# A change to a kernel

A Trainium2 kernel in raw Bass. Each change is traced through the code before it is run; then its result is given, and at the end why.

## The inputs

From the reference program:

~~~python
D_MODEL = 1024
BATCH = 1
SEQ = 512
DEPTH = 1
D_MIX = D_MODEL
M_HEADS = 4
M_DH = D_MODEL // 8
M_WIDTH = M_HEADS * M_DH
CONV_W = 4
CHUNK = 64
A_HEADS = 8
A_DH = D_MODEL // 16
A_WIDTH = A_HEADS * A_DH
IDX_HEADS = 8
IDX_DH = 64
TOPK_MAX = 256
Q_BLOCK = 128
P_HEADS = 8
N_KEYS = 128
N_EXPERTS = N_KEYS * N_KEYS
P_DK = 128
P_TOPK = 16
P_TOK_BLOCK = 128
EPS = 1e-6
_COL_SIZES = (M_WIDTH, M_WIDTH, M_WIDTH, M_WIDTH, M_HEADS, M_HEADS,
              A_WIDTH, A_DH, A_DH, IDX_HEADS * IDX_DH, IDX_DH, IDX_HEADS)
D_IN = 4 * M_WIDTH + 2 * M_HEADS + A_WIDTH + 2 * A_DH + IDX_HEADS * IDX_DH + IDX_DH + IDX_HEADS
F_GATE_OFFSET = 4 * M_WIDTH + M_HEADS
kernel_name = "hymba_mlstm_dsa_peer_block"
_drawn_inputs = setup_inputs
def setup_inputs(seed: int = 0) -> dict:
    key = jax.random.key(seed)
    ks = jax.random.split(key, 20)
    f32 = jnp.float32
    D = D_MODEL
    nrm = lambda k, s: jax.random.normal(k, s, f32)
    x = nrm(ks[0], (BATCH, SEQ, D))
    c = nrm(ks[1], (BATCH, D))
    w_ada = nrm(ks[2], (DEPTH, D, 6 * D)) * (0.5 * D ** -0.5)
    b_ada = nrm(ks[3], (DEPTH, 6 * D)) * 0.02
    norm1_g = 1.0 + 0.02 * nrm(ks[4], (DEPTH, D))
    w_in = nrm(ks[5], (DEPTH, D, D_IN)) * D ** -0.5
    f_bias = jnp.linspace(3.0, 6.0, M_HEADS, dtype=f32)
    b_in = (0.02 * nrm(ks[6], (DEPTH, D_IN))).at[:, F_GATE_OFFSET:F_GATE_OFFSET + M_HEADS].add(f_bias)
    conv_qk = nrm(ks[7], (DEPTH, CONV_W, 2 * M_WIDTH)) * CONV_W ** -0.5
    out_norm_m = 1.0 + 0.02 * nrm(ks[8], (DEPTH, M_WIDTH))
    out_norm_a = 1.0 + 0.02 * nrm(ks[9], (DEPTH, A_WIDTH))
    w_out = nrm(ks[10], (DEPTH, D_MIX, D)) * D_MIX ** -0.5
    norm2_g = 1.0 + 0.02 * nrm(ks[11], (DEPTH, D))
    w_peer_q = nrm(ks[12], (DEPTH, D, P_HEADS * P_DK)) * D ** -0.5
    peer_sub_keys = nrm(ks[13], (DEPTH, P_HEADS, 2, N_KEYS, P_DK // 2)) * (P_DK // 2) ** -0.5
    peer_u = nrm(ks[14], (DEPTH, N_EXPERTS, D)) * D ** -0.5
    peer_v = nrm(ks[15], (DEPTH, N_EXPERTS, D)) * P_HEADS ** -0.5
    final_g = 1.0 + 0.02 * nrm(ks[16], (D,))
    return {"x": x, "c": c, "w_ada": w_ada, "b_ada": b_ada, "norm1_g": norm1_g,
            "w_in": w_in, "b_in": b_in, "conv_qk": conv_qk, "out_norm_m": out_norm_m,
            "out_norm_a": out_norm_a, "w_out": w_out, "norm2_g": norm2_g,
            "w_peer_q": w_peer_q, "peer_sub_keys": peer_sub_keys, "peer_u": peer_u,
            "peer_v": peer_v, "final_g": final_g}
def setup_inputs(seed=0):
    import zlib
    import numpy as np
    out = dict(_drawn_inputs(seed))
    spreads = {}
    factors = {'norm1_g': 4.634,
     'out_norm_m': 79.053,
     'out_norm_a': 49.317,
     'norm2_g': 25.204,
     'final_g': 26.175}
    for name, (base, spread) in spreads.items():
        noise = np.random.default_rng([zlib.crc32(name.encode()), seed]).standard_normal(out[name].shape)
        drawn = base * np.exp(spread * noise) if base else spread * noise
        out[name] = __import__('jax').numpy.asarray(drawn.astype(out[name].dtype))
    for name, factor in factors.items():
        out[name] = (out[name] * factor).astype(out[name].dtype)
    return out
~~~

## The kernel

This version passes the check below. Parts that the changes do not touch are left out, as marked.

~~~python
import concourse.bass as bass
from concourse import mybir
from contextlib import ExitStack
D = 1024
T = 512
P = 128
KB = D // P
NT = T // P
CONV_W = 4
M_HEADS, M_DH = 4, 128
A_HEADS, A_DH = 8, 64
IDX_HEADS = 8
N_SEL = 128
P_HEADS, N_KEYS, P_TOPK = 8, 128, 16
EPS = 1e-6
Z_IQ, Z_IK, Z_MISC, Z_MQ, Z_MK, Z_AQ, Z_AK, Z_MV, Z_MO = 0, 4, 5, 6, 10, 14, 18, 19, 23
Z_TILES = 27
Z_HEAD = 6
ADA_HEAD, ADA_CHUNKS = 8, 24
MISC_MI, MISC_IW, MISC_MF, MISC_AV = 0, 8, 32, 64
C_C, C_BADA, C_N1, C_BIN, C_CONV = 0, 8, 56, 64, 91
C_OUTN, C_N2, C_FG, C_END = 123, 131, 139, 147
GROUPS = 4
GI = N_KEYS // GROUPS
UNIT = 512
RAW_SLOTS, SPLIT_SLOTS = 4, 2
ZU, OU, QU, EU = 2 * Z_TILES, 2 * KB, 2 * KB, 2 * GI
UNITS = ZU + OU + QU + 2 * GROUPS * EU
GT = 8
NEG, TAKEN = -1e30, -3e30
def stream_order():
    order = [("z", 0, ZU), ("o", 0, OU), ("q", 0, QU), ("u", 0, EU), ("u", 1, EU)]
    for g in range(GROUPS - 2):
        order += [("v", g, EU), ("u", g + 2, EU)]
    order += [("v", GROUPS - 2, EU), ("v", GROUPS - 1, EU)]
    first, at = {}, 0
    for name, g, n in order:
        first[name, g] = at
        at += n
    return order, first
class Steps:
    def __init__(self, eng, sem):
        self.eng, self.sem, self.n, self.turn, self.skipped = eng, sem, 0, None, 0
    def did(self, ins):
        ins.then_inc(self.sem, 1)
        self.n += 1
    def settle(self, back=0):
        n = self.n - back
        self.eng.wait_ge(self.sem, n if self.turn is None else self.turn + (n - self.skipped))
    def do(self, ins):
        self.did(ins)
        self.settle()
    def loop(self, start, end, per):
        return _StepLoop(self, start, end, per)
class Rounds(Steps):
    def turn_over(self):
        self.settle()
        self.eng.sem_clear(self.sem)
        self.n = 0
class _StepLoop:
    def __init__(self, steps, start, end, per):
        self.s, self.start, self.end, self.per = steps, start, end, per
    def __enter__(self):
        self.ctx = self.s.eng.Fori(self.start, self.end)
        i = self.ctx.__enter__()
        self.before = self.s.n
        self.s.turn, self.s.skipped = i * self.per, self.start * self.per
        return i
    def __exit__(self, *error):
        assert error[0] or self.s.n - self.before == self.per, (self.s.n - self.before, self.per)
        self.s.turn = None
        self.s.n = self.before + self.per * (self.end - self.start)
        return self.ctx.__exit__(*error)
def build_layer(nc, x_t, cols_in, wada_in, stream_in, keys_in, out):
    fp32, fp32r, u32, bf16 = mybir.dt.float32, mybir.dt.float32r, mybir.dt.uint32, mybir.dt.bfloat16
    ALU, ACT, AX = mybir.AluOpType, mybir.ActivationFunctionType, mybir.AxisListType
    ds = bass.ds
    ORDER, FIRST = stream_order()
    x2_dram = nc.dram_tensor("x2_dram", [P, KB, T], fp32, kind="Internal").ap()
    part_dram = nc.dram_tensor("part_dram", [GROUPS - 1, KB, P, T], fp32, kind="Internal").ap()
    BASE = 16512
    def at(name, shape, offset, dt=fp32):
        size = 2 if dt == bf16 else 4
        for n in shape[1:]:
            size *= n
        assert BASE + offset + size <= 229344, (name, offset, size)
        return nc.alloc_sbuf_tensor_at(name, shape, dt, offset=BASE + offset)
    coef = at("coef", [P, 2 * GI, T], 0)
    A0 = 4 * 2 * GI * T
    hs_hi = at("hs_hi", [P, KB, T], A0, fp32r)
    hs_lo = at("hs_lo", [P, KB, T], A0 + 16384, fp32r)
# ... lines 92 to 110 left out
    ones = at("ones", [P, P], C0 + 1376)
    ident = at("ident", [P, P], C0 + 1888)
    silu_c = at("silu_c", [P, KB], C0 + 2400)
    key_rep = at("key_rep", [P, N_KEYS, GT], C0 + 2432, bf16)
    def fa(name, shape, offset, dt=fp32):
        return at(name, shape, 4 * offset, dt)
    def fb(name, shape, offset, dt=fp32):
        return at(name, shape, B0 + 4 * offset, dt)
    x = fa("x", [P, KB, T], 0)
    z = fa("z", [P, Z_TILES, T], 4096)
    ada_w0 = fa("ada_w0", [P, ADA_HEAD, KB, 256], 16384)
    ada_w = fa("ada_w", [P, 3, KB, 256], 17920)
    qk = fa("qk", [P, 2 * M_HEADS, T], 24064)
    mask = fa("mask", [P, 1280], 28160)
    score = fa("score", [P, 1152], 29440)
# ... lines 126 to 131 left out
    ada_acc = fb("ada_acc", [P, 2, 256], 6200)
# ... lines 133 to 142 left out
    h_tmp = fa("h_tmp", [P, KB, T], 4096)
    rstd = fa("rstd", [P, T], 4096 + T * KB)
# ... lines 145 to 150 left out
    R_LF, R_B, R_W, R_MX, R_M = range(5)
# ... lines 152 to 169 left out
    bank = [nc.alloc_psum_tensor(f"bank{i}", [P, 512], fp32) for i in range(8)]
    ctx = ExitStack()
    with ctx:
        names = {}
        def S(name):
            if name not in names:
                names[name] = ctx.enter_context(nc.semaphore(name))
            return names[name]
        raw_ready = [S(f"raw_ready{i}") for i in range(RAW_SLOTS)]
        block = ctx.enter_context(nc.Block())
        tile_bank = bank[0:2]
        gate_bank = bank[2:4]
        sum_bank = bank[4:8]
        ADA_BESIDE = list(range(1, 7)) + list(range(8, 14)) + list(range(Z_TILES - 4, Z_TILES))
        V_TR = Z_MV + 3
        TILE0 = {("z", 0): 0, ("o", 0): Z_TILES, ("q", 0): Z_TILES + KB}
        for g in range(GROUPS):
            TILE0["u", g] = Z_TILES + 2 * KB + g * GI
        @block.sync
        def _(sp):
            sp.wait_ge(S("x_in"), 16)
            for c in range(ADA_HEAD):
                sp.dma_start(ada_w0[:, c, :, :], wada_in[c]).then_inc(S(f"ada_head{c}"), 16)
            for n in range(RAW_SLOTS):
                sp.dma_start(raw[:, n, :], stream_in[n]).then_inc(raw_ready[n], 16)
            def refill(n, slot):
                sp.wait_ge(S("w_split"), n - (RAW_SLOTS - 1))
                src = stream_in[n] if isinstance(n, int) else stream_in[ds(n, 1), :, :].rearrange("a p f -> (a p) f")
                sp.dma_start(raw[:, slot, :], src).then_inc(raw_ready[slot], 16)
            def refills(first, end):
                turns = (end - first) // RAW_SLOTS
                if turns:
                    with sp.Fori(0, turns) as i:
                        for s in range(RAW_SLOTS):
                            refill(i * RAW_SLOTS + (first + s), (first + s) % RAW_SLOTS)
                for n in range(first + turns * RAW_SLOTS, end):
                    refill(n, n % RAW_SLOTS)
# ... lines 207 to 228 left out
        def coef_lows(eng, own, subtract, g, other=None, halfway=(), beside=None):
            first, buf = FIRST["v", g], (g % 2) * GI
            def clow(k, s, i1):
                eng.wait_ge(S(f"c_high{g}"), k + 1)
                src = coef[:, i1, :] if isinstance(i1, int) else coef[:, ds(i1, 1), :]
                subtract(c_lo[:, s % SPLIT_SLOTS, :], src, c_hi[:, s % SPLIT_SLOTS, :].bitcast(fp32), ALU.subtract
                         ).then_inc(S(f"c_split{g}"), 1)
# ... lines 236 to 259 left out
        def _(pool):
# ... lines 261 to 271 left out
                                      pattern=[[-1, M_HEADS], [0, P]], channel_multiplier=1))
            pool.sem_inc(S("consts"), 1)
            def norm_low(n):
                for k in range(KB):
                    pool.wait_ge(S("h_high"), KB * n + k + 1)
                    pool.tensor_tensor(hs_lo[:, k, :], h_tmp[:, k, :], hs_hi[:, k, :].bitcast(fp32), ALU.subtract
                                       ).then_inc(S("h_low"), 1)
            def low(n, slot):
                pool.wait_ge(S("w_high"), n + 1)
                pool.tensor_tensor(w_lo[:, slot % SPLIT_SLOTS, :], raw[:, slot % RAW_SLOTS, :],
                                   w_hi[:, slot % SPLIT_SLOTS, :].bitcast(fp32), ALU.subtract).then_inc(S("w_split"), 1)
            def lows(first, count):
                with pool.Fori(0, count // 4) as i:
                    for u in range(4):
                        low(i * 4 + (first + u), first + u)
                for n in range(first + count // 4 * 4, first + count):
                    low(n, n)
            norm_low(0)
            own.do(pool.memset(mask[:, 0:P], 0.0))
            pool.affine_select(out=mask[:, 0:P], in_=mask[:, 0:P], compare_op=ALU.is_ge, fill=NEG, base=0,
                               pattern=[[-1, P]], channel_multiplier=1).then_inc(S("mask0"), 1)
            lows(0, ZU + 2)
            for h in range(M_HEADS):
                pool.wait_ge(S("decay_exp"), h + 1)
                off = 0
                for j in range(NT):
# ... lines 298 to 302 left out
            for k in range(KB):
                src = z[:, Z_MO + k, :] if k < 4 else z[:, Z_IQ + k - 4, :]
                pool.wait_ge(S("cat_high"), k + 1)
                pool.tensor_tensor(hs_lo[:, k, :], src, hs_hi[:, k, :].bitcast(fp32), ALU.subtract
                                   ).then_inc(S("cat_low"), 1)
            lows(ZU + 2, OU)
            norm_low(1)
# ... lines 310 to 323 left out
        def _(act):
            own = Steps(act, S("act_own"))
            A = act.activation
            act.dma_start(cols[:, :], cols_in).then_inc(S("cols_in"), 16)
            act.dma_start(x[:, :, :], x_t).then_inc(S("x_in"), 16)
            def ada_load(c):
                act.wait_ge(S("ada_summed"), max(c - 2, ADA_HEAD))
                act.dma_start(ada_w[:, c % 3, :, :], wada_in[c]).then_inc(S(f"ada_in{c % 3}"), 16)
            act.wait_ge(S("cols_in"), 16)
            A(silu_c[:, :], cols[:, C_C:C_C + KB], ACT.Silu).then_inc(S("c_silu"), 1)
            act.wait_ge(S("x_in"), 16)
            for k in range(KB):
                A(sq[:, k, :], x[:, k, :], ACT.Square).then_inc(S("x_sq"), 1)
            act.sem_inc(S("tile_out"), 2)
            def high_at(i, slot, free=True):
                if free:
                    act.wait_ge(S("unit_done"), i * 4 + (slot - 1) if i is not None else slot - 1)
                full = 16 * (slot // RAW_SLOTS + 1)
                act.wait_ge(raw_ready[slot % RAW_SLOTS], i * 16 + full if i is not None else full)
                A(w_hi[:, slot % SPLIT_SLOTS, :], raw[:, slot % RAW_SLOTS, :], ACT.Copy).then_inc(S("w_high"), 1)
            def norm_high(n):
                act.wait_ge(S("mean_ready"), n + 1)
                A(rstd[:, :], rstd[:, :], ACT.Sqrt).then_inc(S("root_ready"), 1)
                for k in range(KB):
                    act.wait_ge(S("h_ready"), KB * n + k + 1)
                    A(hs_hi[:, k, :], h_tmp[:, k, :], ACT.Copy).then_inc(S("h_high"), 1)
            norm_high(0)
            high_at(None, 0, False)
            high_at(None, 1, False)
            def z_out(t, bankno):
                act.wait_ge(S("unit_done"), t * 2 + 2)
                dst = z[:, t, :] if isinstance(t, int) else z[:, ds(t, 1), :]
                b = cols[:, C_BIN + t:C_BIN + t + 1] if isinstance(t, int) else cols[:, ds(t + C_BIN, 1)]
                A(dst, tile_bank[bankno][:, :], ACT.Identity, bias=b).then_inc(S("tile_out"), 1)
            act.wait_ge(S("h_low"), KB)
            for c in range(ADA_HEAD, ADA_HEAD + 3):
                ada_load(c)
            idx_tiles = [t for t in range(1, NT) for h in range(IDX_HEADS)]
# ... lines 362 to 406 left out
            for t in range(NT):
                w = (t + 1) * P
                for h in range(A_HEADS):
# ... lines 410 to 413 left out
                    A(prob_t[:, n % 2, 0:t + 1, :], bank[6 + n % 2][:, 0:w].rearrange("p (s q) -> p s q", q=P),
                      ACT.Copy).then_inc(S("pt_ready"), 1)
                    n += 1
                act.wait_ge(S("att_mean"), t + 1)
                A(o_rs[:, :], o_rs[:, :], ACT.Sqrt).then_inc(S("att_root"), 1)
            for k in range(KB):
# ... lines 420 to 422 left out
                else:
                    act.wait_ge(S("cat_a"), NT)
                A(hs_hi[:, k, :], src, ACT.Copy).then_inc(S("cat_high"), 1)
            act.dma_start(keys[:, :, :], keys_in).then_inc(S("keys_in"), 16)
            def highs(first, count):
                with act.Fori(0, count // 4) as i:
                    for u in range(4):
                        high_at(i, first + u)
            highs(ZU + 2, OU)
            for k in range(KB):
                act.wait_ge(S("tile_out"), TILE0["o", 0] + k + 3)
                A(sq[:, k, :], x[:, k, :], ACT.Square).then_inc(S("x_sq"), 1)
            act.dma_start(x2_dram, x[:, :, :]).then_inc(S("x2_saved"), 16)
            norm_high(1)
            def q_tiles():
                with act.Fori(0, KB // 2) as i:
                    for j in range(2):
                        u = ZU + OU + 2 + 2 * j
                        high_at(i, u)
                        high_at(i, u + 1)
                        t = i * 2 + j
                        act.wait_ge(S("unit_done"), t * 2 + (FIRST["q", 0] + 2))
                        A(q_t[:, ds(t, 1), :], tile_bank[(TILE0["q", 0] + j) % 2][:, :], ACT.Copy
                          ).then_inc(S("tile_out"), 1)
            act.wait_ge(S("h_low"), 2 * KB)
            q_tiles()
            for k in range(NT * P_HEADS // 2):
                act.wait_ge(S("keys_dot"), k + 1)
                t, h = k // 4, 2 * (k % 4)
                A(s12[:, t * P_HEADS + h:t * P_HEADS + h + 2, :, :], bank[4 + k % 2][:, :].rearrange(
                    "p (h a e) -> p h a e", h=2, a=2), ACT.Copy).then_inc(S("s_ready"), 1)
            def u_tiles(g, base=0, count=GI // 2):
                with act.Fori(0, count) as i:
                    for j in range(2):
                        u = FIRST["u", g] + 2 + 2 * j
                        high_at(i, u)
                        high_at(i, u + 1)
                        act.wait_ge(S("unit_done"), i * 4 + (u + 0))
                        A(coef[:, ds(i * 2 + ((g % 2) * GI + j), 1), :], tile_bank[(TILE0["u", g] + j) % 2][:, :],
                          ACT.Gelu).then_inc(S("tile_out"), 1)
            def soft_gates():
                for t in range(NT):
                    act.wait_ge(S("top_shift"), t + 1)
                    A(top[:, t * 8:(t + 1) * 8, :], top[:, t * 8:(t + 1) * 8, :], ACT.Exp).then_inc(S("top_exp"), 1)
                for k in range(3):
                    act.wait_ge(S("slot_tr"), k + 1)
                    dst = (slot_i1, slot_i2, slot_gf)[k]
                    A(dst[:, :], bank[4 + k][:, :], ACT.Copy).then_inc(S("slot_out"), 1)
# ... lines 471 to 473 left out
                def chigh(slot, i1):
                    src = coef[:, i1, :] if isinstance(i1, int) else coef[:, ds(i1, 1), :]
                    A(c_hi[:, slot % SPLIT_SLOTS, :], src, ACT.Copy).then_inc(S(f"c_high{g}"), 1)
# ... lines 477 to 513 left out
        def _(dve):
            own = Steps(dve, S("dve_own"))
            rnd = Rounds(dve, S("dve_round"))
            V = nc.vector
            dve.sem_inc(S("gated"), 2)
            def mean(n, src_bank, rstd=rstd):
                dve.wait_ge(S("sq_sum"), n + 1)
                V.tensor_scalar(rstd[:, :], src_bank[:, :], 1.0 / D, EPS, ALU.mult, ALU.add
                                ).then_inc(S("mean_ready"), 1)
                dve.wait_ge(S("root_ready"), n + 1)
                own.do(V.reciprocal(rstd[:, :], rstd[:, :]))
            def scaled():
                for k in range(KB):
                    own.did(V.tensor_tensor(h_tmp[:, k, :], x[:, k, :], rstd[:, :], ALU.mult))
                own.settle()
            def normed(amp, shift):
                for k in range(KB):
                    V.tensor_scalar(h_tmp[:, k, :], h_tmp[:, k, :], amp[:, k:k + 1], ada[:, shift + k:shift + k + 1],
                                    ALU.mult, ALU.add).then_inc(S("h_ready"), 1)
            def ada_sums(chunks):
                srcs = []
                for c in chunks:
                    if c < ADA_HEAD:
                        dve.wait_ge(S(f"ada_head{c}"), 16)
                        srcs.append(ada_w0[:, c, :, :])
                    else:
                        loads = c // 3 - (ADA_HEAD + (c - ADA_HEAD) % 3) // 3 + 1
                        dve.wait_ge(S(f"ada_in{c % 3}"), 16 * loads)
                        srcs.append(ada_w[:, c % 3, :, :])
                    if c >= 2:
                        dve.wait_ge(S("ada_used"), c - 1)
                for k in range(KB):
                    for c, w in zip(chunks, srcs):
                        acc = ada_acc[:, c % 2, :]
                        if k == 0:
                            ins = V.tensor_scalar(acc, w[:, k, :], silu_c[:, k:k + 1], None, ALU.mult)
                        else:
                            own.settle(0 if k == KB - 1 and c == chunks[-1] else len(chunks) - 1)
                            ins = V.scalar_tensor_tensor(out=acc, in0=w[:, k, :], scalar=silu_c[:, k:k + 1], in1=acc,
                                                         op0=ALU.mult, op1=ALU.add)
                        if k < KB - 1:
                            own.did(ins)
                        else:
                            ins.then_inc(S("ada_summed"), 1)
            dve.wait_ge(S("c_silu"), 1)
            dve.wait_ge(S("cols_in"), 16)
            for c in range(0, ADA_HEAD, 2):
                ada_sums((c, c + 1))
                if c == 2:
                    mean(0, bank[3])
                    dve.wait_ge(S("x_in"), 16)
                    scaled()
            dve.wait_ge(S("cols_in"), 16)
            dve.wait_ge(S("ada_used"), ADA_HEAD)
            own.do(V.tensor_tensor(ada[:, 0:16], bank[2][:, 0:16], cols[:, C_BADA:C_BADA + 16], ALU.add))
            own.do(V.scalar_tensor_tensor(out=amp1[:, :], in0=ada[:, 8:16], scalar=1.0, in1=cols[:, C_N1:C_N1 + 8],
                                          op0=ALU.add, op1=ALU.mult))
            normed(amp1, 0)
            dve.wait_ge(S("consts"), 1)
            dve.wait_ge(S("mask0"), 1)
            for c in range(ADA_HEAD, ADA_HEAD + 6):
                ada_sums((c,))
            def conv_tile(c):
                dve.wait_ge(S("tile_out"), Z_MQ + c + 3)
                src, dst = z[:, Z_MQ + c, :], qk[:, c, :]
                tap = lambda j: cols[:, C_CONV + 4 * c + j:C_CONV + 4 * c + j + 1]
                own.do(V.tensor_scalar(dst, src, tap(CONV_W - 1), None, ALU.mult))
                for back in range(1, CONV_W):
                    ins = V.scalar_tensor_tensor(out=dst[:, back:T], in0=src[:, 0:T - back],
                                                 scalar=tap(CONV_W - 1 - back), in1=dst[:, back:T],
                                                 op0=ALU.mult, op1=ALU.add)
                    if back < CONV_W - 1:
                        own.do(ins)
                ins.then_inc(S("conv"), 1)
            def weights(t, h):
                return misc_t[:, t, MISC_IW + h:MISC_IW + h + 1]
            n, at_score = 0, 0
            for t in range(1, NT):
                w = (t + 1) * P
                dst = score[:, at_score:at_score + w]
                for h in range(IDX_HEADS):
# ... lines 595 to 603 left out
                    n += 1
                    if n % 4 == 0:
                        conv_tile(n // 4 - 1)
                        ada_sums((ADA_HEAD + 5 + n // 4,))
                dve.wait_ge(S("idx_added"), n)
                own.do(V.tensor_scalar(dst, dst, 64.0 ** -0.5 * IDX_HEADS ** -0.5, None, ALU.mult))
                own.did(V.tensor_tensor(dst[:, t * P:w], dst[:, t * P:w], mask[:, 0:P], ALU.add))
# ... lines 611 to 624 left out
                            ).then_inc(S("mask_ready"), 1)
            for c in range(len(spans) * IDX_HEADS // 4, 2 * M_HEADS):
                conv_tile(c)
            for c in range(ADA_CHUNKS - 4, ADA_CHUNKS):
                ada_sums((c,))
            dve.wait_ge(S("soft_f"), 1)
            R = lambda k: rows[0:4, k, :]
            own.do(V.scalar_tensor_tensor(out=R(R_LF), in0=z[32:36, Z_MISC, :], scalar=0.0, in1=rows[32:36, 2, :],
# ... lines 633 to 635 left out
            own.do(V.tensor_tensor(R(R_W), z[0:4, Z_MISC, :], R(R_B), ALU.subtract))
            own.do(V.tensor_tensor_scan(out=R(R_MX), data0=R(R_W), data1=R(R_W), initial=0.0, op0=ALU.max, op1=ALU.max))
            V.tensor_tensor(R(R_M), R(R_B), R(R_MX), ALU.add).then_inc(S("rows_ready"), 1)
            dve.wait_ge(S("ada_used"), ADA_CHUNKS)
            V.tensor_tensor(ada[:, 16:48], bank[2][:, 16:48], cols[:, C_BADA + 16:C_BADA + 48], ALU.add
                            ).then_inc(S("ada_ready"), 1)
            dve.wait_ge(S("ada_ready"), 1)
            own.do(V.scalar_tensor_tensor(out=amp2[:, :], in0=ada[:, 32:40], scalar=1.0, in1=cols[:, C_N2:C_N2 + 8],
                                          op0=ALU.add, op1=ALU.mult))
            dve.wait_ge(S("idx_dot"), len(spans) * IDX_HEADS)
            V.memset(v_aug[:, :, :, M_DH:M_DH + 1], 1.0).then_inc(S("v_ones"), 1)
            n = 0
# ... lines 648 to 697 left out
            for t in range(NT):
# ... lines 699 to 709 left out
                    def finish(m, head):
                        dve.wait_ge(S("o_dot"), m + 1)
                        own.do(V.reciprocal(s_sum[:, m % 2:m % 2 + 1], s_sum[:, m % 2:m % 2 + 1]))
                        V.tensor_scalar(att[:, head, :], bank[2 + m % 2][:, 0:A_DH], s_sum[:, m % 2:m % 2 + 1], None,
                                        ALU.mult).then_inc(S("o_out"), 1)
# ... lines 715 to 720 left out
                own.do(V.reduce_sum(o_rs[:, :], att2[:, :, :], AX.X))
                V.tensor_scalar(o_rs[:, :], o_rs[:, :], 1.0 / A_DH, EPS, ALU.mult, ALU.add).then_inc(S("att_mean"), 1)
                dve.wait_ge(S("att_root"), t + 1)
                own.do(V.reciprocal(o_rs[:, :], o_rs[:, :]))
# ... lines 725 to 736 left out
                                       ).then_inc(S("tile_out"), 1)
            dve.wait_ge(S("tile_out"), TILE0["o", 0] + KB + 2)
            mean(1, bank[3])
            scaled()
            normed(amp2, 24)
            dve.wait_ge(S("s_ready"), NT * P_HEADS // 2)
            H = P_HEADS
            for t in range(NT):
                sl = slice(t * H, (t + 1) * H)
# ... lines 746 to 805 left out
            def one_hots(g, i, par):
                if g or not isinstance(i, int):
                    dve.wait_ge(S("rows_used"), i + (g * (T // GT) - 1))
                keys_of = lambda table, n: table[:, ds(i * GT, GT)].unsqueeze(1).broadcast_to([P, n, GT])
                own.did(V.tensor_tensor(eq1[:, par, :, :], key_rep[:, g * GI:(g + 1) * GI, :], keys_of(slot_i1, GI),
                                        ALU.is_equal))
                V.tensor_tensor(rows2[:, par, :, :], key_rep[:, :, :], keys_of(slot_i2, N_KEYS), ALU.is_equal
                                ).then_inc(S("rows2_ready"), 1)
                own.settle()
                V.tensor_tensor(rows1[:, par, :, :, :], eq1[:, par, :, :].unsqueeze(1).broadcast_to([P, 3, GI, GT]),
                                slot_g[:, :, ds(i * GT, GT)].unsqueeze(2).broadcast_to([P, 3, GI, GT]), ALU.mult
                                ).then_inc(S("rows1_ready"), 1)
            def apply_gates(g, i, par):
                buf = (g % 2) * GI
                dve.wait_ge(S("rows_used"), i + (g * (T // GT) + 1))
                c = coef[:, buf:buf + GI, ds(i * GT, GT)]
                V.tensor_tensor(c, c, gate_bank[par][:, 0:GT * GI].rearrange("p (n e) -> p e n", n=GT), ALU.mult
                                ).then_inc(S("gated"), 1)
# ... lines 824 to 841 left out
            def sums_out(g, half, ds_=range(4)):
                dve.wait_ge(S("unit_done"), FIRST["v", g] + (half + 1) * GI)
                for d in ds_:
                    k = half * 4 + d
                    if g < GROUPS - 1:
                        if half:
                            dve.wait_ge(S(f"part_saved{d}"), 16 * (2 * g + 1))
                        V.tensor_copy(y_stage[g][:, d, :], sum_bank[d][:, :]).then_inc(S("y_out"), 1)
                    else:
                        V.scalar_tensor_tensor(out=part[:, 3, k, :], in0=sum_bank[d][:, :],
                                               scalar=ada[:, 40 + k:41 + k], in1=part[:, 3, k, :],
                                               op0=ALU.mult, op1=ALU.add).then_inc(S("sums_added"), 1)
            def v_phase(g):
                coef_lows(dve, own, V.tensor_tensor, g, None, (lambda: sums_out(g, 0, range(1)),
                                                          lambda: sums_out(g, 0, range(1, 4))))
                sums_out(g, 1)
# ... lines 858 to 876 left out
            def first_half_out():
                dve.wait_ge(S("x2_back"), 16 * KB)
                sums_out(GROUPS - 1, 0, range(1))
            def rest_out():
                sums_out(GROUPS - 1, 0, range(1, 4))
                dve.wait_ge(S("part_back"), 16 * KB * (GROUPS - 1))
                dve.wait_ge(S("sums_added"), 4)
# ... lines 884 to 892 left out
        def _(pe):
            mm = nc.tensor.matmul
            def square_sums(n, sq=sq):
                for k in range(KB):
                    pe.wait_ge(S("x_sq"), KB * n + k + 1)
                    ins = mm(bank[3][:, :], ones[:, :], sq[:, k, :], start=(k == 0), stop=(k == KB - 1))
                ins.then_inc(S("sq_sum"), 1)
            def ada_chunk(c):
                pe.wait_ge(S("ada_summed"), c + 1)
                for j in range(2):
                    ins = mm(bank[2][:, 2 * c + j:2 * c + j + 1], ada_acc[:, c % 2, j * P:(j + 1) * P], ones[:, 0:1],
                             start=True, stop=True)
                ins.then_inc(S("ada_used"), 1)
            def split_unit(u, out_of, start, stop, inputs=None):
                s = u % SPLIT_SLOTS
                half = 4 * (not start)
                for k in range(4):
                    if inputs:
                        pe.wait_ge(S(inputs[0]), inputs[1] + half + k + 1)
                    wh = w_hi[:, s, k * P:(k + 1) * P]
                    mm(out_of, wh, hs_hi[:, half + k, :], start=(start and k == 0), stop=False)
                    mm(out_of, wh, hs_lo[:, half + k, :], start=False, stop=False)
                    ins = mm(out_of, w_lo[:, s, k * P:(k + 1) * P], hs_hi[:, half + k, :], start=False,
                             stop=(stop and k == 3))
                return ins
            def tile(phase, i, j, extra=None, inputs=None):
                u0, t0 = FIRST[phase] + 2 * j, TILE0[phase] + j
                dst = tile_bank[t0 % 2][:, :]
                pe.wait_ge(S("tile_out"), i * 2 + (t0 + 1))
                for h in range(2):
                    pe.wait_ge(S("w_split"), i * 4 + (u0 + h + 1))
                    split_unit(u0 + h, dst, h == 0, h == 1, inputs).then_inc(S("unit_done"), 1)
                    if extra:
                        extra(i, 2 * j + h)
            def tiles(phase, count, extra=None, inputs=None):
                if inputs:
                    for j in range(2):
                        tile(phase, 0, j, extra, inputs if j == 0 else None)
                with pe.Fori(1 if inputs else 0, count // 2) as i:
                    for j in range(2):
                        tile(phase, i, j, extra)
            def transposes(dst, sources):
                for n, src in enumerate(sources):
                    w = src.shape[0]
                    ins = nc.tensor.transpose(dst[:, n * w:(n + 1) * w], src, ident[0:w, 0:w])
                return ins
            pe.wait_ge(S("consts"), 1)
            for c in range(4):
                ada_chunk(c)
                if c == 1:
                    square_sums(0)
            for c in range(4, ADA_HEAD):
                ada_chunk(c)
            idx = [(t, h) for t in range(1, NT) for h in range(IDX_HEADS)]
            def index_product(n):
                t, h = idx[n]
                if n >= 4:
                    pe.wait_ge(S("idx_relu"), n - 3)
                r = slice(64 * (h % 2), 64 * (h % 2) + 64)
                mm(bank[4 + n % 4][:, 0:(t + 1) * P], z[r, Z_IQ + h // 2, t * P:(t + 1) * P],
                   z[r, Z_IK, 0:(t + 1) * P], start=True, stop=True).then_inc(S("idx_dot"), 1)
            def beside(i, unit):
                u = unit - 2 * Z_HEAD
                if u == 1:
# ... lines 957 to 964 left out
                if unit % 2 and 0 <= h < M_HEADS:
                    pe.wait_ge(S("idx_relu"), len(idx))
                    pe.wait_ge(S("tile_out"), Z_MV + h + 3)
                    transposes(bank[4 + h], [z[:, Z_MV + h, t * P:(t + 1) * P] for t in range(NT)]
                               ).then_inc(S("v_tr"), 1)
            for t in range(Z_TILES):
                tile(("z", 0), 0, t, beside, ("h_low", 0) if t == 0 else None)
            pe.wait_ge(S("v_ready"), M_HEADS)
            pe.wait_ge(S("rows_ready"), 1)
            pe.wait_ge(S("misc_ready"), 1)
# ... lines 975 to 984 left out
            for h in range(M_HEADS):
                if h:
                    pe.wait_ge(S("decay_arg"), h)
                mm(bank[2][:, :], sel[0:4, h, :], rows[0:4, R_MX, :], start=True, stop=True).then_inc(S("neg_m"), 1)
                for j in range(NT):
                    if n >= 2:
# ... lines 991 to 1013 left out
            def scores(n):
                t, h = divmod(n, A_HEADS)
                if n >= 2:
                    pe.wait_ge(S("s_masked"), n - 1)
                r = slice(64 * (h % 2), 64 * (h % 2) + 64)
                mm(bank[4 + n % 2][:, 0:(t + 1) * P], z[r, Z_AQ + h // 2, t * P:(t + 1) * P],
                   z[r, Z_AK, 0:(t + 1) * P], start=True, stop=True).then_inc(S("s_dot"), 1)
# ... lines 1021 to 1041 left out
                    transposes(bank[2], [att[:, 2 * f:2 * f + 2, :].rearrange("p h d -> p (h d)") for f in range(4)]
                               ).then_inc(S("att_tr"), 1)
                    pe.wait_ge(S("cat_a"), t + 1)
            tiles(("o", 0), KB, inputs=("cat_low", 0))
            square_sums(1)
            tiles(("q", 0), KB, inputs=("h_low", KB))
            pe.wait_ge(S("tile_out"), TILE0["u", 0] + 2)
            pe.wait_ge(S("keys_in"), 16)
            for k in range(NT * P_HEADS // 2):
# ... lines 1051 to 1058 left out
            def gates(g, q, par):
                pe.wait_ge(S("gated"), q + (g * (T // GT) + 1))
                pe.wait_ge(S("rows1_ready"), q + (g * (T // GT) + 1))
                pe.wait_ge(S("rows2_ready"), q + (g * (T // GT) + 1))
                for n in range(GT):
                    dst = gate_bank[par][:, n * GI:(n + 1) * GI]
                    for k in range(3):
                        ins = mm(dst, rows2[:, par, :, n], rows1[:, par, k, :, n], start=(k == 0), stop=(k == 2))
                ins.then_inc(S("rows_used"), 1)
# ... lines 1068 to 1108 left out
_INS = ["x_t", "cols", "wada", "stream", "keys"]
# ... lines 1110 to 1142 left out
    def units(w):
        n = w.shape[1] // P
        return w.reshape(2, 4, P, n, P).transpose(3, 0, 2, 1, 4).reshape(2 * n, P, UNIT)
# ... lines 1146 to 1162 left out
def kernel(**inputs):
# ... lines 1164 to 1169 left out
    for name in _INS:
        arr = np.ascontiguousarray(laid[name])
        arrays[f"in_{name}"] = arr
        args.append(nc.dram_tensor(f"in_{name}", arr.shape, mybir.dt.float32, kind="ExternalInput").ap())
    out = nc.dram_tensor("out_t", [P, KB, T], mybir.dt.float32, kind="ExternalOutput").ap()
# ... lines 1175 to 1178 left out
~~~

## The check

Each version is built for the chip and then run in the instruction-level simulator with its race detector on. The run must end, and the outputs must be finite and agree with the reference within bounds. A version can fail by a data race, a semaphore race, a deadlock, NaN or inf, wrong values, a read of memory that it has not written, or a refusal by the build. The simulator fills memory that was never written with NaN and refuses most reads of bytes that still belong to an earlier tile.

## Change 1, to the kernel above

~~~diff
--- before.py
+++ after.py
@@ -17,6 +17,7 @@
 Z_TILES = 27
 Z_HEAD = 6
 ADA_HEAD, ADA_CHUNKS = 8, 24
+ADA_DVE = 5
 MISC_MI, MISC_IW, MISC_MF, MISC_AV = 0, 8, 32, 64
 C_C, C_BADA, C_N1, C_BIN, C_CONV = 0, 8, 56, 64, 91
 C_OUTN, C_N2, C_FG, C_END = 123, 131, 139, 147
@@ -119,6 +120,7 @@
     x = fa("x", [P, KB, T], 0)
     z = fa("z", [P, Z_TILES, T], 4096)
     ada_w0 = fa("ada_w0", [P, ADA_HEAD, KB, 256], 16384)
+    ada_acc0 = fa("ada_acc0", [P, ADA_HEAD, 256], 12800)
     ada_w = fa("ada_w", [P, 3, KB, 256], 17920)
     qk = fa("qk", [P, 2 * M_HEADS, T], 24064)
     mask = fa("mask", [P, 1280], 28160)
@@ -180,7 +182,9 @@
         tile_bank = bank[0:2]
         gate_bank = bank[2:4]
         sum_bank = bank[4:8]
-        ADA_BESIDE = list(range(1, 7)) + list(range(8, 14)) + list(range(Z_TILES - 4, Z_TILES))
+        def ada_loads(c):
+            return (c - ADA_HEAD) // 3 + 1
+        ADA_BESIDE = list(range(1, 8)) + list(range(9, 15)) + list(range(Z_TILES - 3, Z_TILES))
         V_TR = Z_MV + 3
         TILE0 = {("z", 0): 0, ("o", 0): Z_TILES, ("q", 0): Z_TILES + KB}
         for g in range(GROUPS):
@@ -272,7 +276,7 @@
                                       pattern=[[-1, M_HEADS], [0, P]], channel_multiplier=1))
             pool.sem_inc(S("consts"), 1)
             def norm_low(n):
-                for k in range(KB):
+                for k in range(KB // 2):
                     pool.wait_ge(S("h_high"), KB * n + k + 1)
                     pool.tensor_tensor(hs_lo[:, k, :], h_tmp[:, k, :], hs_hi[:, k, :].bitcast(fp32), ALU.subtract
                                        ).then_inc(S("h_low"), 1)
@@ -286,11 +290,19 @@
                         low(i * 4 + (first + u), first + u)
                 for n in range(first + count // 4 * 4, first + count):
                     low(n, n)
+            pool.wait_ge(S("rstd0"), 1)
+            pool.wait_ge(S("x_in"), 16)
+            for k in range(KB):
+                own.did(pool.tensor_tensor(h_tmp[:, k, :], x[:, k, :], rstd[:, :], ALU.mult))
+            own.settle()
+            pool.sem_inc(S("x_scaled"), 1)
+            low(0, 0)
+            low(1, 1)
             norm_low(0)
             own.do(pool.memset(mask[:, 0:P], 0.0))
             pool.affine_select(out=mask[:, 0:P], in_=mask[:, 0:P], compare_op=ALU.is_ge, fill=NEG, base=0,
                                pattern=[[-1, P]], channel_multiplier=1).then_inc(S("mask0"), 1)
-            lows(0, ZU + 2)
+            lows(2, ZU)
             for h in range(M_HEADS):
                 pool.wait_ge(S("decay_exp"), h + 1)
                 off = 0
@@ -341,21 +353,30 @@
                 full = 16 * (slot // RAW_SLOTS + 1)
                 act.wait_ge(raw_ready[slot % RAW_SLOTS], i * 16 + full if i is not None else full)
                 A(w_hi[:, slot % SPLIT_SLOTS, :], raw[:, slot % RAW_SLOTS, :], ACT.Copy).then_inc(S("w_high"), 1)
-            def norm_high(n):
+            def root(n):
                 act.wait_ge(S("mean_ready"), n + 1)
                 A(rstd[:, :], rstd[:, :], ACT.Sqrt).then_inc(S("root_ready"), 1)
+            def norm_high(n):
                 for k in range(KB):
                     act.wait_ge(S("h_ready"), KB * n + k + 1)
                     A(hs_hi[:, k, :], h_tmp[:, k, :], ACT.Copy).then_inc(S("h_high"), 1)
-            norm_high(0)
+            for c in range(ADA_HEAD):
+                act.wait_ge(S(f"ada_head{c}"), 16)
+                for k in range(ADA_DVE, KB):
+                    ins = A(ada_w0[:, c, k, :], ada_w0[:, c, k, :], ACT.Copy, scale=silu_c[:, k:k + 1])
+                ins.then_inc(S("ada_scaled"), 1)
+                if c == 2:
+                    root(0)
             high_at(None, 0, False)
             high_at(None, 1, False)
+            norm_high(0)
             def z_out(t, bankno):
                 act.wait_ge(S("unit_done"), t * 2 + 2)
                 dst = z[:, t, :] if isinstance(t, int) else z[:, ds(t, 1), :]
                 b = cols[:, C_BIN + t:C_BIN + t + 1] if isinstance(t, int) else cols[:, ds(t + C_BIN, 1)]
                 A(dst, tile_bank[bankno][:, :], ACT.Identity, bias=b).then_inc(S("tile_out"), 1)
-            act.wait_ge(S("h_low"), KB)
+            act.wait_ge(S("h_low"), KB // 2)
+            act.wait_ge(S("h_low_late"), KB // 2)
             for c in range(ADA_HEAD, ADA_HEAD + 3):
                 ada_load(c)
             idx_tiles = [t for t in range(1, NT) for h in range(IDX_HEADS)]
@@ -433,6 +454,7 @@
                 act.wait_ge(S("tile_out"), TILE0["o", 0] + k + 3)
                 A(sq[:, k, :], x[:, k, :], ACT.Square).then_inc(S("x_sq"), 1)
             act.dma_start(x2_dram, x[:, :, :]).then_inc(S("x2_saved"), 16)
+            root(1)
             norm_high(1)
             def q_tiles():
                 with act.Fori(0, KB // 2) as i:
@@ -444,7 +466,8 @@
                         act.wait_ge(S("unit_done"), t * 2 + (FIRST["q", 0] + 2))
                         A(q_t[:, ds(t, 1), :], tile_bank[(TILE0["q", 0] + j) % 2][:, :], ACT.Copy
                           ).then_inc(S("tile_out"), 1)
-            act.wait_ge(S("h_low"), 2 * KB)
+            act.wait_ge(S("h_low"), KB)
+            act.wait_ge(S("h_low_late"), KB)
             q_tiles()
             for k in range(NT * P_HEADS // 2):
                 act.wait_ge(S("keys_dot"), k + 1)
@@ -522,57 +545,52 @@
                                 ).then_inc(S("mean_ready"), 1)
                 dve.wait_ge(S("root_ready"), n + 1)
                 own.do(V.reciprocal(rstd[:, :], rstd[:, :]))
-            def scaled():
-                for k in range(KB):
-                    own.did(V.tensor_tensor(h_tmp[:, k, :], x[:, k, :], rstd[:, :], ALU.mult))
-                own.settle()
             def normed(amp, shift):
                 for k in range(KB):
                     V.tensor_scalar(h_tmp[:, k, :], h_tmp[:, k, :], amp[:, k:k + 1], ada[:, shift + k:shift + k + 1],
                                     ALU.mult, ALU.add).then_inc(S("h_ready"), 1)
-            def ada_sums(chunks):
-                srcs = []
-                for c in chunks:
-                    if c < ADA_HEAD:
-                        dve.wait_ge(S(f"ada_head{c}"), 16)
-                        srcs.append(ada_w0[:, c, :, :])
+            def ada_sums(c):
+                if c < ADA_HEAD:
+                    dve.wait_ge(S(f"ada_head{c}"), 16)
+                    w, acc, blocks = ada_w0[:, c, :, :], ada_acc0[:, c, :], ADA_DVE
+                else:
+                    dve.wait_ge(S(f"ada_in{c % 3}"), 16 * ada_loads(c))
+                    if c >= ADA_HEAD + 2:
+                        dve.wait_ge(S("ada_used"), c - 1)
+                    w, acc, blocks = ada_w[:, c % 3, :, :], ada_acc[:, c % 2, :], KB
+                for k in range(blocks):
+                    if k == 0:
+                        ins = V.tensor_scalar(acc, w[:, k, :], silu_c[:, k:k + 1], None, ALU.mult)
                     else:
-                        loads = c // 3 - (ADA_HEAD + (c - ADA_HEAD) % 3) // 3 + 1
-                        dve.wait_ge(S(f"ada_in{c % 3}"), 16 * loads)
-                        srcs.append(ada_w[:, c % 3, :, :])
-                    if c >= 2:
-                        dve.wait_ge(S("ada_used"), c - 1)
-                for k in range(KB):
-                    for c, w in zip(chunks, srcs):
-                        acc = ada_acc[:, c % 2, :]
-                        if k == 0:
-                            ins = V.tensor_scalar(acc, w[:, k, :], silu_c[:, k:k + 1], None, ALU.mult)
-                        else:
-                            own.settle(0 if k == KB - 1 and c == chunks[-1] else len(chunks) - 1)
-                            ins = V.scalar_tensor_tensor(out=acc, in0=w[:, k, :], scalar=silu_c[:, k:k + 1], in1=acc,
-                                                         op0=ALU.mult, op1=ALU.add)
-                        if k < KB - 1:
-                            own.did(ins)
-                        else:
-                            ins.then_inc(S("ada_summed"), 1)
+                        ins = V.scalar_tensor_tensor(out=acc, in0=w[:, k, :], scalar=silu_c[:, k:k + 1], in1=acc,
+                                                     op0=ALU.mult, op1=ALU.add)
+                    if k < blocks - 1:
+                        own.do(ins)
+                ins.then_inc(S("ada_summed"), 1)
             dve.wait_ge(S("c_silu"), 1)
             dve.wait_ge(S("cols_in"), 16)
-            for c in range(0, ADA_HEAD, 2):
-                ada_sums((c, c + 1))
+            for c in range(ADA_HEAD):
+                ada_sums(c)
                 if c == 2:
                     mean(0, bank[3])
-                    dve.wait_ge(S("x_in"), 16)
-                    scaled()
+                    dve.sem_inc(S("rstd0"), 1)
+            def late_lows(n):
+                for k in range(KB // 2, KB):
+                    dve.wait_ge(S("h_high"), KB * n + k + 1)
+                    V.tensor_tensor(hs_lo[:, k, :], h_tmp[:, k, :], hs_hi[:, k, :].bitcast(fp32), ALU.subtract
+                                    ).then_inc(S("h_low_late"), 1)
             dve.wait_ge(S("cols_in"), 16)
             dve.wait_ge(S("ada_used"), ADA_HEAD)
             own.do(V.tensor_tensor(ada[:, 0:16], bank[2][:, 0:16], cols[:, C_BADA:C_BADA + 16], ALU.add))
             own.do(V.scalar_tensor_tensor(out=amp1[:, :], in0=ada[:, 8:16], scalar=1.0, in1=cols[:, C_N1:C_N1 + 8],
                                           op0=ALU.add, op1=ALU.mult))
+            dve.wait_ge(S("x_scaled"), 1)
             normed(amp1, 0)
+            late_lows(0)
             dve.wait_ge(S("consts"), 1)
             dve.wait_ge(S("mask0"), 1)
-            for c in range(ADA_HEAD, ADA_HEAD + 6):
-                ada_sums((c,))
+            for c in range(ADA_HEAD, ADA_HEAD + 7):
+                ada_sums(c)
             def conv_tile(c):
                 dve.wait_ge(S("tile_out"), Z_MQ + c + 3)
                 src, dst = z[:, Z_MQ + c, :], qk[:, c, :]
@@ -604,7 +622,7 @@
                     n += 1
                     if n % 4 == 0:
                         conv_tile(n // 4 - 1)
-                        ada_sums((ADA_HEAD + 5 + n // 4,))
+                        ada_sums(ADA_HEAD + 6 + n // 4)
                 dve.wait_ge(S("idx_added"), n)
                 own.do(V.tensor_scalar(dst, dst, 64.0 ** -0.5 * IDX_HEADS ** -0.5, None, ALU.mult))
                 own.did(V.tensor_tensor(dst[:, t * P:w], dst[:, t * P:w], mask[:, 0:P], ALU.add))
@@ -625,8 +643,6 @@
                             ).then_inc(S("mask_ready"), 1)
             for c in range(len(spans) * IDX_HEADS // 4, 2 * M_HEADS):
                 conv_tile(c)
-            for c in range(ADA_CHUNKS - 4, ADA_CHUNKS):
-                ada_sums((c,))
             dve.wait_ge(S("soft_f"), 1)
             R = lambda k: rows[0:4, k, :]
             own.do(V.scalar_tensor_tensor(out=R(R_LF), in0=z[32:36, Z_MISC, :], scalar=0.0, in1=rows[32:36, 2, :],
@@ -636,6 +652,8 @@
             own.do(V.tensor_tensor(R(R_W), z[0:4, Z_MISC, :], R(R_B), ALU.subtract))
             own.do(V.tensor_tensor_scan(out=R(R_MX), data0=R(R_W), data1=R(R_W), initial=0.0, op0=ALU.max, op1=ALU.max))
             V.tensor_tensor(R(R_M), R(R_B), R(R_MX), ALU.add).then_inc(S("rows_ready"), 1)
+            for c in range(ADA_CHUNKS - 3, ADA_CHUNKS):
+                ada_sums(c)
             dve.wait_ge(S("ada_used"), ADA_CHUNKS)
             V.tensor_tensor(ada[:, 16:48], bank[2][:, 16:48], cols[:, C_BADA + 16:C_BADA + 48], ALU.add
                             ).then_inc(S("ada_ready"), 1)
@@ -737,8 +755,11 @@
                                        ).then_inc(S("tile_out"), 1)
             dve.wait_ge(S("tile_out"), TILE0["o", 0] + KB + 2)
             mean(1, bank[3])
-            scaled()
+            for k in range(KB):
+                own.did(V.tensor_tensor(h_tmp[:, k, :], x[:, k, :], rstd[:, :], ALU.mult))
+            own.settle()
             normed(amp2, 24)
+            late_lows(1)
             dve.wait_ge(S("s_ready"), NT * P_HEADS // 2)
             H = P_HEADS
             for t in range(NT):
@@ -899,16 +920,21 @@
                 ins.then_inc(S("sq_sum"), 1)
             def ada_chunk(c):
                 pe.wait_ge(S("ada_summed"), c + 1)
+                parts = [ada_acc[:, c % 2, :]]
+                if c < ADA_HEAD:
+                    pe.wait_ge(S("ada_scaled"), c + 1)
+                    parts = [ada_acc0[:, c, :]] + [ada_w0[:, c, k, :] for k in range(ADA_DVE, KB)]
                 for j in range(2):
-                    ins = mm(bank[2][:, 2 * c + j:2 * c + j + 1], ada_acc[:, c % 2, j * P:(j + 1) * P], ones[:, 0:1],
-                             start=True, stop=True)
+                    for n, part_sum in enumerate(parts):
+                        ins = mm(bank[2][:, 2 * c + j:2 * c + j + 1], part_sum[:, j * P:(j + 1) * P], ones[:, 0:1],
+                                 start=(n == 0), stop=(n == len(parts) - 1))
                 ins.then_inc(S("ada_used"), 1)
             def split_unit(u, out_of, start, stop, inputs=None):
                 s = u % SPLIT_SLOTS
                 half = 4 * (not start)
                 for k in range(4):
                     if inputs:
-                        pe.wait_ge(S(inputs[0]), inputs[1] + half + k + 1)
+                        inputs(half + k)
                     wh = w_hi[:, s, k * P:(k + 1) * P]
                     mm(out_of, wh, hs_hi[:, half + k, :], start=(start and k == 0), stop=False)
                     mm(out_of, wh, hs_lo[:, half + k, :], start=False, stop=False)
@@ -931,17 +957,17 @@
                 with pe.Fori(1 if inputs else 0, count // 2) as i:
                     for j in range(2):
                         tile(phase, i, j, extra)
+            def normed_input(n):
+                half = KB // 2
+                return lambda k: pe.wait_ge(S("h_low" if k < half else "h_low_late"), n * half + k % half + 1)
             def transposes(dst, sources):
                 for n, src in enumerate(sources):
                     w = src.shape[0]
                     ins = nc.tensor.transpose(dst[:, n * w:(n + 1) * w], src, ident[0:w, 0:w])
                 return ins
             pe.wait_ge(S("consts"), 1)
-            for c in range(4):
-                ada_chunk(c)
-                if c == 1:
-                    square_sums(0)
-            for c in range(4, ADA_HEAD):
+            square_sums(0)
+            for c in range(ADA_HEAD):
                 ada_chunk(c)
             idx = [(t, h) for t in range(1, NT) for h in range(IDX_HEADS)]
             def index_product(n):
@@ -968,7 +994,7 @@
                     transposes(bank[4 + h], [z[:, Z_MV + h, t * P:(t + 1) * P] for t in range(NT)]
                                ).then_inc(S("v_tr"), 1)
             for t in range(Z_TILES):
-                tile(("z", 0), 0, t, beside, ("h_low", 0) if t == 0 else None)
+                tile(("z", 0), 0, t, beside, normed_input(0) if t == 0 else None)
             pe.wait_ge(S("v_ready"), M_HEADS)
             pe.wait_ge(S("rows_ready"), 1)
             pe.wait_ge(S("misc_ready"), 1)
@@ -1042,9 +1068,9 @@
                     transposes(bank[2], [att[:, 2 * f:2 * f + 2, :].rearrange("p h d -> p (h d)") for f in range(4)]
                                ).then_inc(S("att_tr"), 1)
                     pe.wait_ge(S("cat_a"), t + 1)
-            tiles(("o", 0), KB, inputs=("cat_low", 0))
+            tiles(("o", 0), KB, inputs=lambda k: pe.wait_ge(S("cat_low"), k + 1))
             square_sums(1)
-            tiles(("q", 0), KB, inputs=("h_low", KB))
+            tiles(("q", 0), KB, inputs=normed_input(1))
             pe.wait_ge(S("tile_out"), TILE0["u", 0] + 2)
             pe.wait_ge(S("keys_in"), 16)
             for k in range(NT * P_HEADS // 2):
~~~

### Trace

**Step 1. The hunks in order.**
- `ADA_DVE = 5` is new. `ada_acc0` [P, 8, 256] sits at word 12800.
- `ada_loads` is a helper. `ADA_BESIDE` becomes tiles 1..7, 9..14, 24..26.
- Pool `norm_low` covers k 0..3. Pool also forms `h_tmp = x*rstd`, increments `x_scaled`, does `low(0)` and `low(1)`, and `lows` starts at 2.
- ACT: `root` is split off. For eight chunks, blocks 5..7 of `ada_w0` are scaled in place by `silu_c` (`ada_scaled`). The first two highs precede `norm_high(0)`. Waits on `h_low_late` are added.
- DVE: `scaled` is removed for norm 0. `ada_sums` takes one chunk. `rstd0` and `late_lows` are new. Seven chunks follow norm 0, and the last three move behind `rows_ready`.
- PE: `ada_chunk` sums four parts in bank 2, `square_sums(0)` goes first, and `inputs` becomes a callable.

**Step 2. Space of `ada_acc0`.** Words 12800 + 2048 end at 14848. `z` covers 4096..17920, so the buffer lies on z tiles 17..21. `h_tmp` is 4096..8192 and `rstd` is 8192..8704. `ada_w0` starts at 16384, so it does not meet the new buffer. The place of `sq` is left out. Tile 17 is written long after `ada_used` reaches 8, because DVE needs that count before `normed`, and every z tile needs normed inputs. No new end of memory is reached.

**Step 3. Chunk sums on DVE and PE.** For c = 0, DVE adds blocks 0..4 with `own.do` between links, and the last link increments `ada_summed`. ACT scales blocks 5, 6, 7. PE waits on both counts at c+1, then runs four matmuls per column with `start` on n=0 and `stop` on n=3. Columns are handled one after another, so the bank-wide clearing of written bits by a later `start` does not disturb an open group; finished data stay. That matches the Trainium skill's page on PSUM. For c = 7 both waits are for 8. Eight blocks are counted once each.

**Step 4. Is the first normalisation ordered?** DVE's `mean` ends in `own.do(reciprocal)`, so `sem_inc(rstd0)` follows completion. Pool waits for it and for `x_in`, makes eight products, settles, and increments `x_scaled`. DVE waits on that before `normed` rewrites `h_tmp`. For `sq_sum` PE needs the squares and Pool's `consts`, and no chunk; ACT runs `root(0)` after chunk 2 and DVE reaches `mean` after chunk 2. Neither needs the other's later chunks, so no cycle closes here.

**Step 5. Low halves.** Pool gives `h_low` 1..4 and DVE gives `h_low_late` 1..4 for norm 0; norm 1 brings both to 8. The lambda asks for n*4 + k%4 + 1: k=0 wants 1, k=4 wants late 1, k=7 late 4; for n=1, k=7 wants late 8. `late_lows` reads what DVE itself wrote, but the wait on `h_high` runs through `h_ready`, which closes that read. ACT waits 4 and 4 before z tiles overwrite `h_tmp`, and 8 and 8 before q.

**Step 6. Weight units.** Pool handles 0 and 1, then `lows(2, 108)` gives 27 trips of four: first units 2..5, last 106..109. The old call also ended at 109, so `lows(ZU + 2, OU)` follows on. ACT makes highs 0 and 1 without needing Pool's `low`.

**Step 7. Reuse of the chunk memory.** `mask[:, 0:P]` at word 28160 is 11776 words into `ada_w0`: chunk 5, block 6, a block now read by PE. Pool writes it after `norm_low(0)`, whose `h_high` follows `h_ready`, which follows `ada_used` ≥ 8. The chunk loads into `ada_w` wait behind the same chain. Covered.

**Step 8. Later chunks.** DVE does 8..14, then 8+6+1=15 through 20, then 21..23. Chunk 10 waits `ada_used` ≥ 9, so `ada_acc` slot 0 is free. Chunks 8 and 9 have never-used slots. `ADA_BESIDE` has 7+6+3 = 16 entries, one for each chunk 8..23. Loads: chunk 8 uses slot 2, count (0)//3+1 = 1; chunk 11 count 2; chunk 23 count 6.

**Step 9. Could the last three chunks hang?** They now stand after `wait_ge(S("soft_f"), 1)`, while PE consumes them beside tiles 24..26. If ACT made `soft_f` only after z tile 26 there would be a cycle. The ACT lines for it and the body of `beside` are left out, so this remains an unconfirmed hazard.

**Step 10. The scale operand on ACT.** The new line is `A(ada_w0[:, c, k, :], ada_w0[:, c, k, :], ACT.Copy, scale=silu_c[:, k:k + 1])`. A [P, 1] scale is allowed for this engine. Who writes `silu_c`? ACT does: `A(silu_c[:, :], ...Silu).then_inc(S("c_silu"), 1)`. Who waits on `c_silu`? In the printed lines, only DVE.

On ACT, between the write and the first read, stand a wait on `x_in`, eight squares, a `sem_inc` and a wait on `ada_head0`. The first two waits concern input DMAs. `ada_head0` is incremented by SP's transfer, which waits only on `x_in`. None carries the Silu's completion. Only from c = 3 on does `root(0)`'s wait on `mean_ready` reach back through DVE's `c_silu` wait. Chunks 0, 1 and 2 read `silu_c` with queue order alone.

**Step 11. Is queue order enough?** The Trainium skill's VectorE page says a same-engine read-after-write needs a semaphore, and names a ScalarE accumulator output used as the next op's `scale` as read stale. It also says one intervening op removes the staleness in the measured VectorE/ScalarE cases, and eight squares intervene here, so silicon would likely read good values. That is timing rather than an ordering edge. The kernel's own style agrees that an edge is expected: DVE increments `ada_ready` and at once waits on it, and chains such as the one in `ada_sums` use `own.do`. A detector that orders by semaphores finds the Silu write and the scaled copy unordered on every schedule.

**Step 12. Forecast.** Counts, accumulation groups and memory reuse close. The hang in step 9 rests on unseen lines. The unordered ACT read of `silu_c` for chunks 0..2 is in plain view, comes earliest in the run, and does not depend on schedule. A data race is the likeliest first failure; the remaining doubt is whether the detector counts same-engine ACT pairs with many ops between.

Verdict before the run: it fails with a data race (chance of passing: 35 in 100).

### Result

The version failed with a data race.

~~~text
RaceCondition: Single-core race (core 0)
READ(silu_c_72) without proper synchronization with prior op WRITE(silu_c_72) which is Activation instruction #3, but this READ is only synchronized with Activation instructions through #0.
Prior Instruction I-1094 : ACT Activation wait:S[cols_in]>=16 out=[dt.float32@silu_c_72_set:[[8, 128], [1, 8]]] in=[dt.float32@cols_65_set:[[147, 128], [1, 8]], 0, 1, 0] func=ActivationFunctionType.Silu  update:S[c_silu]++1
Current Instruction I-1106 : ACT Activation wait:S[ada_head0]>=16 out=[dt.float32@ada_w0_76_set+1280:[[16384, 128], [1, 256]]] in=[dt.float32@ada_w0_76_set+1280:[[16384, 128], [1, 256]], 0, dt.float32@silu_c_72_set+5:[[8, 128], [1, 1]], 0] func=ActivationFunctionType.Copy 
~~~

## Trying a fix

Steps 10 and 11 found this race: WRITE(silu_c_72), I-1094, is the Silu; READ, I-1106 at offset silu_c_72_set+5, is chunk 0's scale for k = 5. ACT waits only on ada_head0 >= 16. It must wait for c_silu, once, before the loop.

~~~diff
--- before.py
+++ after.py
@@ -361,4 +361,5 @@
                     act.wait_ge(S("h_ready"), KB * n + k + 1)
                     A(hs_hi[:, k, :], h_tmp[:, k, :], ACT.Copy).then_inc(S("h_high"), 1)
+            act.wait_ge(S("c_silu"), 1)
             for c in range(ADA_HEAD):
                 act.wait_ge(S(f"ada_head{c}"), 16)
~~~

The wait orders the Silu before all scaled copies, for chunks 0 to 7. It adds no increment, so DVE's wait on c_silu is untouched, and it cannot hang because the Silu stands earlier in the same queue. The other printed handovers close. What remains is a fault the race hid, likely around soft_f and the last three chunks, whose ACT lines are left out. Chance of passing: 84 in 100.

The patched version passed the check.

The run confirms that the wait on `c_silu` closes the race and that none of the checked faults stood behind it; the patched version was not run on a chip. The patch cures the fault and gives up no part of the change. The wait could also stand just before the first scaled copy. "ACT waits only on ada_head0 >= 16" is false: ACT also waits on `x_in`. The forecast's fault "likely around soft_f" was a guess at left-out lines; none showed.

## Why change 1 failed

The deciding rule comes from the message and agrees with the Trainium skill's VectorE page: a same-engine read-after-write on ACT needs a wait or an explicit drain. Before the change, in the printed lines, DVE alone read `silu_c`, after `dve.wait_ge(S("c_silu"), 1)`.

Harm on a chip is unclear: the stale reads that the page reports were made by the next op, and here eight squares and a wait on a DMA stand between the write and the first read.

The trace in hindsight. The forecast was right, for the right cause; step 10 decided it.

Step 2 is false in "z tiles 17..21": words 12800 to 14848 cover tiles 17 to 20. Step 6 is false in "`lows(2, 108)` gives 27 trips" and "ended at 109": `ZU` is 54, so 13 trips take units 2 to 53, then 54 and 55 follow singly, and the old call also ended at 55. Step 11 widens the page with "one intervening op removes the staleness in the measured VectorE/ScalarE cases": the page names one intervening DVE op.

Step 9 rested on left-out lines. The patched version keeps that order of the last three chunks and passed, so no hang arises in the simulator. Step 12's doubt is settled: the detector does object to ACT against ACT across eight ops.

To carry over. When a change lets an engine read a buffer that this engine itself wrote, as a scale or otherwise, look for a wait on that engine that carries the write's completion. Waits on input DMAs whose issuer had not waited, directly or through others, for that write, and ops queued between, do not supply it.
